# Hybrid decoder layer: block-sparse paged attention, gated spatial MLP and feed-forward

A Trainium2 kernel in Tile, and a series of changes to it. Each change is traced through the code, then its result is given.

The kernel runs one decoder layer over 256 prompt tokens and eight batches of four new tokens, with activations stored feature by token. Each `product` call streams weight blocks by DMA, splits them into two float32r parts and accumulates three matmuls per block into each of two PSUM banks of `acc`, which its `done` callback reads. For the new tokens, `scores` transposes cached key pages and multiplies them by `Q`, `softmax` keeps the three best past blocks plus the new tokens, and `values` multiplies the weights by cached value pages. The `weave` helper interleaves that cache work with the dense work in code order, one step at a time. Tile slots per tag and the tracked reads and writes of every tile order the engines, and SBUF pools on two sides open and close as the phases pass.

## The inputs

The reference program's inputs, by name, type and shape:

~~~text
x_prompt: float32 [1, 256, 2048]
x_sample: float32 [8, 4, 2048]
cache_k: float32 [1, 160, 128, 8, 128]
cache_v: float32 [1, 160, 128, 8, 128]
page_table: int32 [8, 16]
p_prompt: float32 [1, 1, 256, 256]
p_sample: float32 [1, 8, 4, 256]
g_pre_mix: float32 [1, 2048]
w_in: float32 [1, 2048, 5120]
g_vnorm: float32 [1, 1024]
w_spatial: float32 [1, 8, 128, 128]
b_spatial: float32 [1, 8, 128]
w_a_out: float32 [1, 1024, 2048]
w_b_out: float32 [1, 1024, 2048]
w_gate: float32 [1, 2048, 4096]
w_o: float32 [1, 2048, 2048]
g_post_mix: float32 [1, 2048]
g_pre_ffn: float32 [1, 2048]
w_ffn_in: float32 [1, 2048, 11264]
w_ffn_out: float32 [1, 5632, 2048]
g_post_ffn: float32 [1, 2048]
g_ple: float32 [1, 2048]
w_ple_gate: float32 [1, 2048, 2048]
w_ple: float32 [1, 256, 2048]
~~~

## The kernel

This version passes the check below.

~~~python
from contextlib import ExitStack
import numpy as np
import concourse.bass as bass
import concourse.tile as tile
from concourse import mybir
from concourse._compat import with_exitstack
F32 = mybir.dt.float32
F32R = mybir.dt.float32r
I32 = mybir.dt.int32
AF = mybir.ActivationFunctionType
ALU = mybir.AluOpType
AX = mybir.AxisListType
PSUM = bass.MemoryType.PSUM
D = 2048
KD = D // 128
SEQ = 256
NB = 8
NS = 4
PAST = 2048
PAGE = 128
NPG = PAST // PAGE
H = 8
HD = 128
TOPK = 3
BLK = 256
NBLK = PAST // BLK
NPOOL = 160
FF = 5632
PLE = 256
EPS = 1e-6
NEG = -1e30
T = SEQ + NB * NS
TS = NB * NS
SCALE = HD ** -0.5
GC = 256
QUADS = NPG // 4
WR, BIG, MAIN = 4, 3, 490.0
C_ID, C_G, C_OWN, C_L = 0, 128, 256, 256 + TS * NB
C_PERM = C_L + NBLK * NBLK
C_CAUS, C_COS, C_SIN = 0, 128, 128 + T
C_MIX = C_SIN + T
C_TRI, C_BD, C_R = 0, 128, 128 + NB
C_GM = C_R + TS
def constants():
    i = np.arange(128)
    t = np.arange(TS)
    part, h2, q = i // 8 % 4, i // 4 % 2, i % 4
    head = h2 * 4 + i // 32
    perm = np.zeros((128, C_PERM), np.float32)
    perm[:, C_ID:C_ID + 128] = np.eye(128)
    perm[:, C_G:C_G + 128] = (head[:, None] == head[None, :]) & (q[:, None] == q[None, :])
    for b in range(NB):
        ok = (part[:, None] == 0) & (t[None, :] // NS == b) & (t[None, :] % NS <= q[:, None])
        perm[:, C_OWN + b * TS:C_OWN + (b + 1) * TS] = np.where(ok, 0.0, NEG)
    n = np.arange(NBLK)
    perm[:, C_L:C_L + NBLK * NBLK] = (n[None, :] < n[:, None]).reshape(-1)
    c = np.zeros((128, C_MIX), np.float32)
    c[:, C_CAUS:C_CAUS + 128] = np.where(i[None, :] <= i[:, None], 0.0, NEG)
    m = np.zeros((128, C_GM), np.float32)
    m[:, C_TRI:C_TRI + 128] = (i[:, None] <= i[None, :])
    m[:TS, C_BD:C_BD + NB] = t[:, None] // NS == np.arange(NB)[None, :]
    m[:NS, C_R:C_R + TS] = np.arange(NS)[:, None] == t[None, :] % NS
    half = HD // 8
    e = (np.float32(-2.0) * np.arange(half, dtype=np.float32) / np.float32(2 * half)).astype(np.float32)
    freqs = np.power(np.float32(500000.0), e).astype(np.float32)
    pos = np.concatenate([np.arange(SEQ), PAST + t % NS]).astype(np.float32)
    ang = (pos[None, :] * freqs[:, None]).astype(np.float32)
    c[:2 * half, C_COS:C_COS + T] = np.tile(np.cos(ang), (2, 1))
    c[:2 * half, C_SIN:C_SIN + T] = np.concatenate([-np.sin(ang), np.sin(ang)])
    return perm, c, m
def drain(gen):
    for _ in gen:
        pass
def weave(a, ta, b, tb):
    pa = pb = 0.0
    while a or b:
        if a and (not b or pa * tb <= pb * ta):
            c = next(a, None)
            if c is None:
                a = None
            else:
                pa += c
                yield c
        else:
            c = next(b, None)
            if c is None:
                b = None
            else:
                pb += c
@with_exitstack
def tile_hybrid_step(ctx: ExitStack, tc: tile.TileContext, a: dict, o: list):
    nc = tc.nc
    y_p, y_s, kp_o, vp_o, ks_o, vs_o, gv_o = o
    perm = ctx.enter_context(tc.tile_pool(name="perm", bufs=1, side="left"))
    def pool(name, side):
        st = ExitStack()
        return st.enter_context(tc.tile_pool(name=name, bufs=1, side=side, reuse_waits="tile")), st
    p_h, end_h = pool("p_h", "left")
    p_kv, end_kv = pool("p_kv", "left")
    p_x0, end_x0 = pool("p_x0", "right")
    acc = ctx.enter_context(tc.tile_pool(name="acc", bufs=4, space=PSUM))
    aux = ctx.enter_context(tc.tile_pool(name="aux", bufs=3, space=PSUM))
    long = ctx.enter_context(tc.tile_pool(name="long", bufs=1, space=PSUM))
    cst = perm.tile([128, 128], F32, name="cst")
    nc.sync.dma_start(cst, a["c_perm"][:, :128])
    ident = cst
    x_tok = [p_x0.tile([128, D], F32, name=f"x{j}") for j in range(3)]
    xp = a["x_prompt"].rearrange("b s d -> (b s) d")
    xs = a["x_sample"].rearrange("b s d -> (b s) d")
    srcs = [(xp[0:128], 128), (xp[128:256], 128), (xs, TS)]
    for (src, n), t in zip(srcs, x_tok):
        nc.sync.dma_start(t[:n], src)
    gl = p_x0.tile([88, 128], F32, name="gl")
    for i, name in enumerate(["g_pre_mix", "g_post_mix", "g_pre_ffn", "g_post_ffn", "g_ple"]):
        nc.scalar.dma_start(gl[16 * i:16 * i + 16], a[name].rearrange("l (k p) -> (l k) p", p=128))
    nc.scalar.dma_start(gl[80:88], a["g_vnorm"].rearrange("l (k p) -> (l k) p", p=128))
    pt_sb = p_kv.tile([1, NB * NPG], I32, name="pt_sb")
    nc.scalar.dma_start(pt_sb, a["page_table"].rearrange("b n -> (b n)")[None, :])
    kcst = p_kv.tile([128, C_PERM - 128], F32, name="kcst")
    nc.scalar.dma_start(kcst, a["c_perm"][:, 128:])
    ones_d = perm.tile([128, 128], F32, name="ones_d")
    nc.vector.memset(ones_d, 1.0 / D)
    def bank(shape, name, pool=None, tag=None):
        return (pool or aux).tile(shape, F32, name=name, tag=tag or (pool or aux).name)
    gains = perm.tile([128, 88], F32, name="gains")
    gp = bank([128, 88], "gp")
    nc.tensor.transpose(gp, gl, ident[:88, :88])
    nc.vector.tensor_copy(gains, gp)
    g_pre, g_pm, g_pf, g_pof, g_pl, g_vn = (gains[:, 16 * i:min(16 * i + 16, 88)] for i in range(6))
    def rstd_of(dst, ms):
        nc.vector.tensor_scalar(dst, ms, EPS, None, op0=ALU.add)
        nc.vector.reciprocal(dst, dst)
        nc.scalar.activation(dst, dst, AF.Sqrt)
    hh = p_h.tile([128, KD, T], F32R, name="hh")
    hl = p_h.tile([128, KD, T], F32R, name="hl")
    for j, ((_, n), t) in enumerate(zip(srcs, x_tok)):
        st = p_x0.tile([128, 3], F32, name="st", bufs=3)
        for c in range(2):
            junk = perm.tile([128, 1024], F32, name="junk", tag="wl", bufs=3)
            nc.scalar.activation(junk[:n], t[:n, c * 1024:c * 1024 + 1024], AF.Square, accum_out=st[:n, c:c + 1])
        nc.vector.tensor_tensor(st[:n, 2:3], st[:n, 0:1], st[:n, 1:2], ALU.add)
        nc.vector.tensor_scalar(st[:n, 2:3], st[:n, 2:3], 1.0 / D, None, op0=ALU.mult)
        rstd_of(st[:n, 2:3], st[:n, 2:3])
        nc.vector.tensor_scalar(t[:n], t[:n], st[:n, 2:3], None, op0=ALU.mult)
    for k in range(KD):
        pt = bank([128, T], "pt")
        for j, ((_, n), t) in enumerate(zip(srcs, x_tok)):
            nc.tensor.transpose(pt[:, j * 128:j * 128 + n], t[:n, k * 128:k * 128 + 128], ident[:n, :n])
        nc.scalar.activation(hh[:, k], pt, AF.Copy, scale=g_pre[:, k:k + 1])
        nc.vector.scalar_tensor_tensor(hl[:, k], pt, g_pre[:, k:k + 1], hh[:, k], op0=ALU.mult, op1=ALU.subtract)
    end_x0.close()
    p_a, end_a = pool("p_a", "right")
    cm = p_a.tile([128, C_MIX], F32, name="cm")
    nc.scalar.dma_start(cm, a["c_mix"])
    def product(w, c0, ks, part, done, name):
        accs = [bank([128, T], f"{name}{t}", acc) for t in range(2)]
        n = len(ks)
        for k0 in range(0, n, 4):
            m = min(4, n - k0)
            raw = perm.tile([128, 4, GC], F32, name="wr", bufs=WR)
            r0 = ks[k0] * 128
            nc.sync.dma_start(raw[:, :m], w[r0:r0 + m * 128, c0:c0 + GC].rearrange("(k p) c -> p k c", p=128))
            wh = perm.tile([128, 4, GC], F32R, name="wh", bufs=3)
            wl = perm.tile([128, 4, GC], F32R, name="wl", tag="wl", bufs=3)
            nc.scalar.copy(wh[:, :m], raw[:, :m])
            nc.vector.tensor_tensor(wl[:, :m], raw[:, :m], wh[:, :m], ALU.subtract)
            for i in range(m):
                k = k0 + i
                xh, xl = part(k)
                for t in range(2):
                    c = slice(t * 128, t * 128 + 128)
                    nc.tensor.matmul(accs[t], wh[:, i, c], xh, start=k == 0, stop=False)
                    nc.tensor.matmul(accs[t], wh[:, i, c], xl, start=False, stop=False)
                    nc.tensor.matmul(accs[t], wl[:, i, c], xh, start=False, stop=k == n - 1)
            yield 0.74 * m
        done(accs)
        yield 0.0
    K16, K8 = list(range(16)), list(range(8))
    def hpart(k):
        return hh[:, k], hl[:, k]
    w_in = a["w_in"].rearrange("l k c -> (l k) c")
    w_gate = a["w_gate"].rearrange("l k c -> (l k) c")
    A = p_h.tile([128, H, T], F32, name="A")
    qT = A
    kT = p_a.tile([128, H, T], F32, name="kT")
    v_tok = p_a.tile([128, 2, H * HD], F32, name="v_tok")
    vo = p_kv.tile([TS, H * HD], F32, name="vo")
    cos = cm[:32, C_COS:C_COS + T][:, None, :].to_broadcast([32, 2, T])
    sin = cm[:32, C_SIN:C_SIN + T][:, None, :].to_broadcast([32, 2, T])
    swap = [(i + 16) % 32 for i in range(32)]
    def rope(dst, accs, h):
        for t in range(2):
            nc.scalar.copy(dst[:, h + t], accs[t])
        r = p_a.tile([32, 2, T], F32, name="rope", bufs=1)
        nc.vector.stream_shuffle(r, dst[:32, h:h + 2], swap)
        nc.vector.tensor_tensor(r, r, sin, ALU.mult)
        nc.vector.tensor_tensor(dst[:32, h:h + 2], dst[:32, h:h + 2], cos, ALU.mult)
        nc.vector.tensor_tensor(dst[:32, h:h + 2], dst[:32, h:h + 2], r, ALU.add)
    def to_tokens(src, dst, dst_s):
        pt = bank([128, 3, 128], "tt")
        for j in range(3):
            n = 128 if j < 2 else TS
            nc.tensor.transpose(pt[:n, j], src[:, j * 128:j * 128 + n], ident)
        nc.scalar.copy(dst, pt[:, 0:2])
        nc.vector.tensor_copy(dst_s, pt[:TS, 2])
    def rows(out_p):
        return out_p.rearrange("l b (j p) h d -> p (l b j) (h d)", p=128)
    def q_gen():
        for g in range(4):
            yield from product(w_in, g * GC, K16, hpart, lambda x, g=g: rope(qT, x, 2 * g), "q")
    qs = p_kv.tile([128, H, TS], F32, name="qs")
    ko = p_kv.tile([128, H, TS], F32, name="ko")
    def k_gen():
        def done(x, h):
            rope(kT, x, h)
            c = p_a.tile([128, 2, GC], F32, name="k_tok", bufs=2)
            cs = p_a.tile([TS, GC], F32, name="ks_tok", bufs=2)
            for t in range(2):
                to_tokens(kT[:, h + t], c[:, :, t * 128:t * 128 + 128], cs[:, t * 128:t * 128 + 128])
            nc.gpsimd.dma_start(rows(kp_o)[:, :, h * HD:h * HD + GC], c)
            nc.gpsimd.dma_start(ks_o.rearrange("l b s h d -> (l b s) (h d)")[:, h * HD:h * HD + GC], cs)
        for g in range(4):
            yield from product(w_in, H * HD + g * GC, K16, hpart, lambda x, g=g: done(x, 2 * g), "k")
        nc.gpsimd.tensor_copy(ko, kT[:, :, SEQ:])
    def v_gen():
        def done(x, h):
            for t in range(2):
                vT = p_a.tile([128, T], F32, name="vT", bufs=2)
                nc.scalar.copy(vT, x[t])
                c = slice((h + t) * HD, (h + t) * HD + HD)
                to_tokens(vT, v_tok[:, :, c], vo[:, c])
        for g in range(4):
            yield from product(w_in, 2 * H * HD + g * GC, K16, hpart, lambda x, g=g: done(x, 2 * g), "v")
        nc.gpsimd.dma_start(rows(vp_o), v_tok)
        nc.gpsimd.dma_start(vs_o.rearrange("l b s h d -> (l b s) (h d)"), vo)
    caus = cm[:, C_CAUS:C_CAUS + 128]
    def softmax2(s, n):
        st = p_a.tile([128, 4], F32, name="sm2", bufs=2)
        nc.vector.tensor_reduce(st[:, 0:2], s, axis=AX.X, op=ALU.max)
        nc.vector.tensor_tensor(s, s, st[:, 0:2][:, :, None].to_broadcast([128, 2, n]), ALU.subtract)
        nc.scalar.activation(s, s, AF.Exp)
        nc.vector.tensor_reduce(st[:, 2:4], s, axis=AX.X, op=ALU.add)
        nc.vector.reciprocal(st[:, 2:4], st[:, 2:4])
        nc.vector.tensor_tensor(s, s, st[:, 2:4][:, :, None].to_broadcast([128, 2, n]), ALU.mult)
    def prompt_gen():
        for h in range(0, H, 2):
            p0 = p_a.tile([128, 2, 128], F32, name="p0", bufs=1)
            p1 = p_a.tile([128, 2, 256], F32, name="p1", bufs=1)
            cb = caus[:, None, :].to_broadcast([128, 2, 128])
            s0 = bank([128, 2, 128], "s0")
            s1 = bank([128, 2, 256], "s1")
            for t in range(2):
                nc.tensor.matmul(s0[:, t], qT[:, h + t, 0:128], kT[:, h + t, 0:128], start=True, stop=True)
            for t in range(2):
                nc.tensor.matmul(s1[:, t], qT[:, h + t, 128:256], kT[:, h + t, 0:256], start=True, stop=True)
            nc.vector.scalar_tensor_tensor(p0, s0, SCALE, cb, op0=ALU.mult, op1=ALU.add)
            nc.scalar.activation(p1[:, :, 0:128], s1[:, :, 0:128], AF.Copy, scale=SCALE)
            nc.vector.scalar_tensor_tensor(p1[:, :, 128:256], s1[:, :, 128:256], SCALE, cb, op0=ALU.mult, op1=ALU.add)
            softmax2(p0, 128)
            softmax2(p1, 256)
            yield 2.8
            for t in range(2):
                tp = bank([128, 3, 128], "tp")
                nc.tensor.transpose(tp[:, 0], p0[:, t], ident)
                nc.tensor.transpose(tp[:, 1], p1[:, t, 0:128], ident)
                nc.tensor.transpose(tp[:, 2], p1[:, t, 128:256], ident)
                pT = p_a.tile([128, 3, 128], F32, name="pT", bufs=1)
                nc.vector.tensor_copy(pT, tp)
                ov = bank([128, 256], "ov")
                v0 = v_tok[:, 0, (h + t) * 128:(h + t + 1) * 128]
                v1 = v_tok[:, 1, (h + t) * 128:(h + t + 1) * 128]
                nc.tensor.matmul(ov[:, 0:128], v0, pT[:, 0], start=True, stop=True)
                nc.tensor.matmul(ov[:, 128:256], v0, pT[:, 1], start=True, stop=False)
                nc.tensor.matmul(ov[:, 128:256], v1, pT[:, 2], start=False, stop=True)
                nc.scalar.copy(A[:, h + t, 0:SEQ], ov)
            yield 2.0
    w_b = a["w_b_out"].rearrange("l k c -> (l k) c")
    late = {}
    def gmlp_gen():
        p_bb, late["end_bb"] = pool("p_bb", "right")
        p_g, end_g = pool("p_g", "right")
        late["p_bb"] = p_bb
        gm = p_g.tile([128, C_GM], F32, name="gm")
        nc.sync.dma_start(gm, a["c_gm"])
        wsp = p_g.tile([128, H, 128], F32, name="wsp", tag="vn")
        nc.sync.dma_start(wsp, a["w_spatial"].rearrange("l g t s -> t (l g) s"))
        brow = p_g.tile([H, 128], F32, name="brow")
        nc.sync.dma_start(brow, a["b_spatial"].rearrange("l g t -> (l g) t"))
        wst = p_g.tile([128, H, 128], F32, name="wst")
        tri = gm[:, C_TRI:C_TRI + 128][:, None, :].to_broadcast([128, 4, 128])
        for g in range(0, H, 4):
            tp = bank([128, 4, 128], "wt")
            for t in range(4):
                nc.tensor.transpose(tp[:, t], wsp[:, g + t], ident)
            nc.vector.tensor_tensor(wst[:, g:g + 4], tp, tri, ALU.mult)
        w4 = p_g.tile([NS, H, NS], F32, name="w4")
        nc.vector.tensor_copy(w4, wst[:NS, :, :NS])
        rp = bank([TS, H, NS], "rp")
        nc.tensor.matmul(rp, gm[:NS, C_R:C_R + TS], w4, start=True, stop=True)
        wr = p_g.tile([TS, H, NS], F32, name="w4r")
        nc.vector.tensor_copy(wr, rp)
        bd = p_g.tile([TS, H, NB, NS], F32, name="bd")
        for g in range(H):
            nc.vector.tensor_tensor(bd[:, g], wr[:, g][:, None, :].to_broadcast([TS, NB, NS]),
                                    gm[:TS, C_BD:C_BD + NB][:, :, None].to_broadcast([TS, NB, NS]), ALU.mult)
        bs = p_g.tile([H, NB, NS], F32, name="bs")
        nc.vector.tensor_copy(bs, brow[:, :NS][:, None, :].to_broadcast([H, NB, NS]))
        yield 2.0
        vg = p_bb.tile([128, H, T], F32, name="vg", tag="bb")
        st = p_g.tile([128, T], F32, name="lnst")
        s2 = p_g.tile([128, T], F32, name="lns2")
        def done_vg(x, h):
            for t in range(2):
                nc.scalar.activation(vg[:, h + t], x[t], AF.Gelu_apprx_tanh)
        for g in range(4):
            yield from product(w_in, 3 * H * HD + H * 128 + g * GC, K16, hpart, lambda x, g=g: done_vg(x, 2 * g), "g")
        def mean(src):
            ps = bank([128, T], "lnp")
            nc.tensor.matmul(ps, ones_d, src, start=True, stop=True)
            return ps
        nc.vector.tensor_reduce(st, vg.rearrange("p g t -> p t g"), axis=AX.X, op=ALU.add)
        m = mean(st)
        nc.scalar.mul(st, m, float(D // (H * 128)))
        nc.vector.tensor_tensor(vg, vg, st[:, None, :].to_broadcast([128, H, T]), ALU.subtract)
        for g in range(H):
            sq = p_g.tile([128, T], F32, name="lnsq", bufs=2)
            nc.scalar.activation(s2 if g == 0 else sq, vg[:, g], AF.Square)
            if g:
                nc.vector.tensor_tensor(s2, s2, sq, ALU.add)
        m = mean(s2)
        nc.scalar.mul(s2, m, float(D // (H * 128)))
        rstd_of(s2, s2)
        yield 2.0
        vn = p_g.tile([128, 2, H * 128], F32, name="vn", tag="vn")
        vns = p_g.tile([TS, H * 128], F32, name="vns")
        for g in range(H):
            nc.vector.scalar_tensor_tensor(vg[:, g], vg[:, g], g_vn[:, g:g + 1], s2, op0=ALU.mult, op1=ALU.mult)
            c = slice(g * 128, g * 128 + 128)
            to_tokens(vg[:, g], vn[:, :, c], vns[:, c])
            if g % 2:
                yield 0.8
        nc.gpsimd.dma_start(gv_o.rearrange("l b s c -> (l b s) c"), vns)
        bb = p_bb.tile([128, 2, H, T], F32R, name="bhl", tag="bb")
        late["bb"] = bb
        def sel(g):
            return ident[:H, g:g + 1].to_broadcast([H, 128])
        def done_u(x, h):
            for t in range(2):
                g = h + t
                u = p_g.tile([128, T], F32, name="u", bufs=2)
                nc.scalar.activation(u, x[t], AF.Gelu_apprx_tanh)
                sp = bank([128, T], "sp")
                for c in range(2):
                    cs = slice(c * 128, c * 128 + 128)
                    nc.tensor.matmul(sp[:, cs], vn[:, c, g * 128:g * 128 + 128], wst[:, g], start=True, stop=False)
                    nc.tensor.matmul(sp[:, cs], sel(g), brow, start=False, stop=True)
                nc.tensor.matmul(sp[:, SEQ:], vns[:, g * 128:g * 128 + 128], bd[:, g].rearrange("p b s -> p (b s)"),
                                 start=True, stop=False)
                nc.tensor.matmul(sp[:, SEQ:], sel(g), bs.rearrange("p b s -> p (b s)"), start=False, stop=True)
                nc.vector.tensor_tensor(u, u, sp, ALU.mult)
                nc.scalar.copy(bb[:, 0, g], u)
                nc.vector.tensor_tensor(bb[:, 1, g], u, bb[:, 0, g], ALU.subtract)
        for g in range(4):
            yield from product(w_in, 3 * H * HD + g * GC, K16, hpart, lambda x, g=g: done_u(x, 2 * g), "u")
        end_g.close()
    def gate_gen():
        p_t, late["end_t"] = pool("p_t", "right")
        late["p_t"] = p_t
        tb = p_t.tile([128, KD, T], F32, name="tb")
        bb = late["bb"]
        def done_b(x, g):
            for t in range(2):
                nc.scalar.copy(tb[:, 2 * g + t], x[t])
        def done_g(x, g):
            for t in range(2):
                m = 2 * g + t
                sg = p_t.tile([128, T], F32, name="sg", bufs=4)
                nc.scalar.activation(sg, x[t], AF.Sigmoid)
                nc.vector.tensor_tensor(tb[:, m], tb[:, m], sg, ALU.mult)
        def done_a(x, g):
            for t in range(2):
                nc.scalar.activation(ta[:, 2 * g + t], x[t], AF.Sigmoid)
        for g in range(8):
            yield from product(w_b, g * GC, K8, lambda k: (bb[:, 0, k], bb[:, 1, k]), lambda x, g=g: done_b(x, g), "b")
        ta = late["p_bb"].tile([128, KD, T], F32, name="ta", tag="bb")
        late["ta"], late["tb"] = ta, tb
        for g in range(8):
            yield from product(w_gate, D + g * GC, K16, hpart, lambda x, g=g: done_g(x, g), "gb")
        for g in range(8):
            yield from product(w_gate, g * GC, K16, hpart, lambda x, g=g: done_a(x, g), "ga")
    def main_gen():
        yield from v_gen()
        yield from prompt_gen()
        end_a.close()
        yield from gmlp_gen()
        yield from gate_gen()
    ck = a["cache_k"].rearrange("l n p h d -> (l n) p (h d)")
    cv = a["cache_v"].rearrange("l n p h d -> (l n) p (h d)")
    same = kcst[:, C_G - 128:C_G]
    own = kcst[:, C_OWN - 128:C_OWN - 128 + NB * TS].rearrange("p (b t) -> p b t", t=TS)
    before = kcst[:, C_L - 128:C_L - 128 + NBLK * NBLK].rearrange("p (n m) -> p n m", m=NBLK)
    inv = p_kv.tile([128, NB], F32, name="inv")
    qr = p_kv.tile([128, 4, H, TS], F32, name="qr")
    qb = [p_kv.tile([128, 32, 32], F32, name=f"qb{i}") for i in range(2)]
    qo = [p_kv.tile([128, H, 32], F32, name=f"qo{i}") for i in range(2)]
    mx = [p_kv.tile([128, 32], F32, name=f"mx{i}") for i in range(2)]
    P = [None] * NB
    issued = []
    def page_loads(src, b, t, dsts):
        with ExitStack() as st:
            if len(issued) >= 4:
                st.enter_context(tc.issue_after(issued[-4].ins))
            r = nc.sync.value_load(pt_sb[0:1, b * NPG + t:b * NPG + t + 1], min_val=0, max_val=NPOOL - 1)
        pg = src[bass.ds(r, 1)]
        for dst, view in dsts:
            d = nc.sync.dma_start(dst, view(pg))
        issued.append(d)
    def q_parts():
        for t in qb + qo + mx:
            nc.gpsimd.memset(t, 0.0)
        spread = p_kv.tile([128, 4, 4, 32], F32, name="spread", tag="page", bufs=3)
        nc.vector.tensor_copy(spread, ident.rearrange("p (d i) -> p d i", i=32)[:, :, None, :].to_broadcast([128, 4, 4, 32]))
        for half in range(2):
            ps = bank([128, 2, H, TS], "qrp")
            for i in range(2):
                dq = 2 * half + i
                nc.tensor.matmul(ps[:, i], spread[:, dq].rearrange("p a i -> p (a i)"),
                                 qs, start=True, stop=True)
            nc.scalar.copy(qr[:, 2 * half:2 * half + 2], ps)
    def pages(s):
        return s[:, :PAST // 4].rearrange("p (n j t) -> p n t j", t=4, j=32)
    def scores(b):
        Q = qb[b % 2].rearrange("p (h d g) c -> p h d g c", h=2, d=4)
        for part in range(4):
            r = slice(32 * part, 32 * part + 32)
            for h2 in range(2):
                c = 8 * part + 4 * h2
                nc.gpsimd.tensor_copy(Q[r, h2, :, :, c:c + 4], qr[r, :, 4 * h2:4 * h2 + 4, b * NS:b * NS + NS])
        sp = bank([128, NPG, 32], "scores", long)
        for quad in range(QUADS):
            kt = [p_kv.tile([128, 4, 512], F32, name="kt", tag="big", bufs=BIG) for _ in range(2)]
            for t in range(4):
                raw = p_kv.tile([128, H * HD], F32, name="page", bufs=3)
                page_loads(ck, b, 4 * quad + t, [(raw, lambda pg: pg.rearrange("o p c -> (o p) c"))])
                for h2 in range(2):
                    nc.vector.transpose(kt[h2][:, t], raw[:, 512 * h2:512 * h2 + 512])
                if t < 3:
                    yield 1.0
            for h2 in range(2):
                for dq in range(4):
                    for g in range(4):
                        nc.tensor.matmul(sp[32 * g:32 * g + 32, 4 * quad:4 * quad + 4], Q[:, h2, dq, g],
                                         kt[h2][:, :, 128 * g + 32 * dq:128 * g + 32 * dq + 32],
                                         start=h2 == 0 and dq == 0, stop=h2 == 1 and dq == 3)
            yield 1.0
        P[b] = p_kv.tile([128, PAST // 4 + TS], F32, name=f"P{b}")
        nc.scalar.activation(pages(P[b]), sp.rearrange("p (n t) j -> p n t j", t=4), AF.Copy, scale=SCALE)
    def softmax(b):
        s = P[b]
        w = qo[b % 2].rearrange("p (h g) c -> p h g c", h=2)
        q4 = qs[:, :, b * NS:b * NS + NS].rearrange("p (h g) q -> p h g q", h=2)
        for h2 in range(2):
            nc.gpsimd.tensor_copy(w[:, h2, :, 4 * h2:4 * h2 + 4], q4[:, h2])
        op = bank([128, TS], "own")
        for h2 in range(2):
            for g in range(4):
                nc.tensor.matmul(op[32 * g:32 * g + 32], w[:, h2, g], ko[:, 4 * h2 + g], start=h2 == 0, stop=h2 == 1)
        so = s[:, PAST // 4:]
        nc.vector.scalar_tensor_tensor(so, op, SCALE, own[:, b], op0=ALU.mult, op1=ALU.add)
        gp = p_kv.tile([128, QUADS, 4], F32, name="gpage", bufs=2)
        nc.vector.tensor_reduce(gp, pages(s), axis=AX.X, op=ALU.add)
        g = p_kv.tile([128, NBLK], F32, name="gate", bufs=2)
        nc.vector.tensor_reduce(g, gp.rearrange("p n (u v) -> p (n u) v", v=2), axis=AX.X, op=ALU.add)
        gs = bank([128, NBLK], "gsum")
        nc.tensor.matmul(gs, same, g, start=True, stop=True)
        nc.vector.tensor_copy(g, gs)
        gn = g[:, :, None].to_broadcast([128, NBLK, NBLK])
        gm = g[:, None, :].to_broadcast([128, NBLK, NBLK])
        gt = p_kv.tile([128, NBLK, NBLK], F32, name="gt")
        ge = p_kv.tile([128, NBLK, NBLK], F32, name="ge")
        nc.vector.tensor_tensor(gt, gm, gn, ALU.is_gt)
        nc.vector.tensor_tensor(ge, gm, gn, ALU.is_equal)
        nc.vector.tensor_tensor(ge, ge, before, ALU.mult)
        nc.vector.tensor_tensor(gt, gt, ge, ALU.add)
        pen = p_kv.tile([128, NBLK], F32, name="pen", bufs=2)
        nc.vector.tensor_reduce(pen, gt, axis=AX.X, op=ALU.add)
        nc.vector.tensor_scalar(gp.rearrange("p n (u v) -> p (n u) v", v=2), pen[:, :, None].to_broadcast([128, NBLK, 2]),
                                float(TOPK) - 0.5, NEG, op0=ALU.is_gt, op1=ALU.mult)
        nc.vector.tensor_tensor(pages(s), pages(s), gp[:, :, :, None].to_broadcast([128, QUADS, 4, 32]), ALU.add)
        m = mx[b % 2]
        nc.vector.tensor_reduce(m[:, 0:1], s, axis=AX.X, op=ALU.max)
        mt = p_kv.tile([128, 32], F32, name="mt", bufs=2)
        nc.vector.transpose(mt, m)
        mr = p_kv.tile([128, 8], F32, name="mr", bufs=2)
        nc.vector.tensor_reduce(mr, mt.rearrange("p (a k) -> p k a", k=8), axis=AX.X, op=ALU.max)
        nc.vector.tensor_scalar(mt.rearrange("p (a k) -> p a k", k=8), mr[:, None, :].to_broadcast([128, 4, 8]),
                                -1.0, None, op0=ALU.mult)
        nm = p_kv.tile([128, 32], F32, name="nm", bufs=2)
        nc.vector.transpose(nm, mt)
        rs = p_kv.tile([128, 1], F32, name="rs", bufs=2)
        nc.scalar.activation(s, s, AF.Exp, bias=nm[:, 0:1], accum_out=rs)
        rp = bank([128, 1], "rsum")
        nc.tensor.matmul(rp, same, rs, start=True, stop=True)
        nc.vector.reciprocal(inv[:, b:b + 1], rp)
    def weights_T(b):
        t = p_kv.tile([128, 1024], F32, name="pt", tag="page", bufs=3)
        pp = bank([128, QUADS, 128], "ptp")
        for quad in range(QUADS):
            nc.tensor.transpose(pp[:, quad], P[b][:, quad * 128:quad * 128 + 128], ident)
        po = bank([TS, 128], "pop")
        nc.tensor.matmul(po, P[b][:, PAST // 4:], ident, start=True, stop=True)
        nc.scalar.copy(t[:, 0:512], pp.rearrange("p n r -> p (n r)"))
        nc.scalar.copy(t[:TS, 512:640], po)
        nc.gpsimd.memset(t[:, 640:896], 0.0)
        return t
    def values(b, t):
        pT = t[:, 0:512].rearrange("p (n r) -> p n r", r=128)
        oa = bank([128, 2, HD], "values", long)
        vv = vo.rearrange("p (h g d) -> p h g d", h=2, d=HD)
        for g in range(4):
            nc.tensor.matmul(oa[32 * g:32 * g + 8], t[:TS, 512 + 32 * g:512 + 32 * g + 8], vv[:, :, g],
                             start=True, stop=False)
        for quad in range(QUADS):
            vt = [p_kv.tile([128, 2, H * HD], F32, name="vt", tag="big", bufs=BIG) for _ in range(2)]
            for i in range(4):
                page_loads(cv, b, 4 * quad + i, [
                    (vt[half][i::4], lambda pg, half=half: pg[:, half * 64:half * 64 + 64].rearrange(
                        "o (a j) c -> j (o a) c", j=32)) for half in range(2)])
                if i < 3:
                    yield 1.0
            for part in range(4):
                v = vt[part // 2][:, part % 2].rearrange("p (h g d) -> p h g d", h=2, d=HD)
                for g in range(4):
                    nc.tensor.matmul(oa[32 * g:32 * g + 8], pT[:, quad, 32 * g + 8 * part:32 * g + 8 * part + 8],
                                     v[:, :, g], start=False, stop=quad == QUADS - 1 and part == 3)
            yield 1.0
        ob = t[:, 640:896].rearrange("p (h d) -> p h d", h=2)
        for g in range(4):
            r = slice(32 * g, 32 * g + 8)
            if g % 2:
                nc.scalar.activation(ob[r], oa[r], AF.Copy, scale=inv[r, b:b + 1])
            else:
                nc.vector.tensor_scalar(ob[r], oa[r], inv[r, b:b + 1], None, op0=ALU.mult)
        at = bank([128, H, NS], "at")
        for h2 in range(2):
            pick = ident.rearrange("p (g r) -> p g r", r=32)[:, :, 4 * h2:4 * h2 + 4]
            nc.tensor.matmul(at[:, 4 * h2:4 * h2 + 4], ob[:, h2], pick, start=True, stop=True)
        nc.vector.tensor_copy(A[:, :, SEQ + b * NS:SEQ + b * NS + NS], at)
    def cache_gen():
        for b in range(NB):
            yield from scores(b)
            if b:
                softmax(b - 1)
        softmax(NB - 1)
        t = weights_T(0)
        for b in range(NB):
            nxt = weights_T(b + 1) if b < NB - 1 else None
            yield from values(b, t)
            t = nxt
    drain(q_gen())
    nc.gpsimd.tensor_copy(qs, qT[:, :, SEQ:])
    drain(k_gen())
    q_parts()
    drain(weave(main_gen(), MAIN, cache_gen(), 256.0))
    end_kv.close()
    ta, tb = late["ta"], late["tb"]
    p_ab, end_ab = pool("p_ab", "right")
    ah = p_ab.tile([128, H, T], F32R, name="ah")
    al = p_ab.tile([128, H, T], F32R, name="al")
    nc.scalar.copy(ah, A)
    nc.vector.tensor_tensor(al, A, ah, ALU.subtract)
    end_h.close()
    p_x, _x = pool("p_x", "left")
    x1 = p_x.tile([128, KD, T], F32, name="x1")
    p_m, end_m = pool("p_m", "left")
    mh = p_m.tile([128, KD, T], F32R, name="mh")
    ml = p_m.tile([128, KD, T], F32R, name="ml")
    mo_f = p_m.tile([128, KD, T], F32, name="mo_f")
    w_a = a["w_a_out"].rearrange("l k c -> (l k) c")
    def mix_gen():
        for g in range(8):
            def done(x):
                for t in range(2):
                    m = 2 * g + t
                    nc.vector.tensor_tensor(ta[:, m], ta[:, m], x[t], ALU.mult)
                    nc.vector.tensor_tensor(ta[:, m], ta[:, m], tb[:, m], ALU.add)
                    nc.scalar.copy(mh[:, m], ta[:, m])
                    nc.vector.tensor_tensor(ml[:, m], ta[:, m], mh[:, m], ALU.subtract)
            yield from product(w_a, g * GC, K8, lambda k: (ah[:, k], al[:, k]), done, "a")
    drain(mix_gen())
    end_ab.close()
    late["end_t"].close()
    late["end_bb"].close()
    p_xt, end_xt = pool("p_xt", "left")
    for c in range(4):
        xc = [p_xt.tile([128, 512], F32, name=f"xc{j}", bufs=2) for j in range(3)]
        for (src, n), t in zip(srcs, xc):
            nc.sync.dma_start(t[:n], src[:, c * 512:c * 512 + 512])
        for k in range(4):
            pt = bank([128, T], "pt")
            for j, ((_, n), t) in enumerate(zip(srcs, xc)):
                nc.tensor.transpose(pt[:, j * 128:j * 128 + n], t[:n, k * 128:k * 128 + 128], ident[:n, :n])
            nc.vector.tensor_copy(x1[:, 4 * c + k], pt)
    w_o = a["w_o"].rearrange("l k c -> (l k) c")
    p_n, end_n = pool("p_n", "right")
    ssq = {}
    def add_square(key, src):
        if key not in ssq:
            ssq[key] = p_n.tile([128, T], F32, name=f"ssq_{key}", tag="ssq", bufs=2)
            nc.scalar.activation(ssq[key], src, AF.Square)
        else:
            q = p_n.tile([128, T], F32, name="sq", bufs=3)
            nc.scalar.activation(q, src, AF.Square)
            nc.gpsimd.tensor_tensor(ssq[key], ssq[key], q, ALU.add)
    def norm_of(key):
        ps = bank([128, T], "nrm")
        nc.tensor.matmul(ps, ones_d, ssq[key], start=True, stop=True)
        r = p_n.tile([128, T], F32, name=f"r_{key}", tag="rstd", bufs=3)
        rstd_of(r, ps)
        return r
    def wo_done(x, g):
        for t in range(2):
            nc.scalar.copy(mo_f[:, 2 * g + t], x[t])
            add_square("mo", mo_f[:, 2 * g + t])
    for g in range(8):
        drain(product(w_o, g * GC, K16, lambda k: (mh[:, k], ml[:, k]), lambda x, g=g: wo_done(x, g), "o"))
    p_z, end_z = pool("p_z", "right")
    zh = p_z.tile([128, KD, T], F32R, name="zh")
    zl = p_z.tile([128, KD, T], F32R, name="zl")
    def residual(src, rstd, g_post, g_next, key):
        for m in range(KD):
            nc.vector.scalar_tensor_tensor(src[:, m], src[:, m], g_post[:, m:m + 1], rstd, op0=ALU.mult, op1=ALU.mult)
            nc.vector.tensor_tensor(x1[:, m], x1[:, m], src[:, m], ALU.add)
            nc.scalar.activation(zh[:, m], x1[:, m], AF.Copy, scale=g_next[:, m:m + 1])
            nc.vector.scalar_tensor_tensor(zl[:, m], x1[:, m], g_next[:, m:m + 1], zh[:, m],
                                           op0=ALU.mult, op1=ALU.subtract)
            add_square(key, x1[:, m])
    residual(mo_f, norm_of("mo"), g_pm, g_pf, "x1")
    end_xt.close()
    end_m.close()
    r2 = norm_of("x1")
    w_fi = a["w_ffn_in"].rearrange("l k c -> (l k) c")
    w_fo = a["w_ffn_out"].rearrange("l k c -> (l k) c")
    HT = FF // 128 // 2
    p_f, end_f = pool("p_f", "left")
    dh = p_f.tile([128, HT, T], F32R, name="dh", tag="dh")
    dl = p_f.tile([128, HT, T], F32R, name="dl")
    fo = p_f.tile([128, KD, T], F32, name="fo")
    def zpart(k):
        return zh[:, k], zl[:, k]
    for half in range(2):
        for g in range(HT // 2):
            c0 = half * HT * 128 + g * GC
            sg = [p_f.tile([128, T], F32, name="fs", bufs=4) for _ in range(2)]
            def done_a(x):
                for t in range(2):
                    nc.vector.tensor_tensor(sg[t], x[t], r2, ALU.mult)
                    nc.scalar.activation(sg[t], sg[t], AF.Silu)
                    nc.vector.tensor_tensor(sg[t], sg[t], r2, ALU.mult)
            def done_g(x):
                for t in range(2):
                    m = 2 * g + t
                    nc.vector.tensor_tensor(sg[t], sg[t], x[t], ALU.mult)
                    nc.scalar.copy(dh[:, m], sg[t])
                    nc.vector.tensor_tensor(dl[:, m], sg[t], dh[:, m], ALU.subtract)
            drain(product(w_fi, c0, K16, zpart, done_a, "fa"))
            drain(product(w_fi, FF + c0, K16, zpart, done_g, "fg"))
        def fo_done(x, g):
            for t in range(2):
                m = 2 * g + t
                if half == 0:
                    nc.scalar.copy(fo[:, m], x[t])
                else:
                    nc.vector.tensor_tensor(fo[:, m], fo[:, m], x[t], ALU.add)
                    add_square("fo", fo[:, m])
        ks = list(range(half * HT, half * HT + HT))
        for g in range(8):
            drain(product(w_fo, g * GC, ks, lambda k: (dh[:, k], dl[:, k]), lambda x, g=g: fo_done(x, g), "f"))
    pp_ = a["p_prompt"].rearrange("l b s c -> (l b s) c")
    ps_ = a["p_sample"].rearrange("l b s c -> (l b s) c")
    psrc = [(pp_[0:128], 128), (pp_[128:256], 128), (ps_, TS)]
    p_tok = [p_n.tile([128, PLE], F32, name=f"ptok{j}") for j in range(3)]
    for (src, n), t in zip(psrc, p_tok):
        nc.sync.dma_start(t[:n], src)
    ph = p_n.tile([128, 2, T], F32R, name="ph")
    pl = p_n.tile([128, 2, T], F32R, name="pl")
    for k in range(2):
        pt = bank([128, T], "pt")
        for j, ((_, n), t) in enumerate(zip(psrc, p_tok)):
            nc.tensor.transpose(pt[:, j * 128:j * 128 + n], t[:n, k * 128:k * 128 + 128], ident[:n, :n])
        nc.scalar.copy(ph[:, k], pt)
        nc.vector.tensor_tensor(pl[:, k], pt, ph[:, k], ALU.subtract)
    w_ple = a["w_ple"].rearrange("l k c -> (l k) c")
    w_pg = a["w_ple_gate"].rearrange("l k c -> (l k) c")
    le = p_f.tile([128, KD, T], F32, name="le", tag="dh")
    def le_done(x, g):
        for t in range(2):
            nc.scalar.copy(le[:, 2 * g + t], x[t])
    for g in range(8):
        drain(product(w_ple, g * GC, [0, 1], lambda k: (ph[:, k], pl[:, k]), lambda x, g=g: le_done(x, g), "le"))
    residual(fo, norm_of("fo"), g_pof, g_pl, "x2")
    r3 = norm_of("x2")
    outs = [y_p.rearrange("b s d -> (b s) d")[0:128], y_p.rearrange("b s d -> (b s) d")[128:256],
            y_s.rearrange("b s d -> (b s) d")]
    def pg_done(x, g):
        for t in range(2):
            m = 2 * g + t
            gt = p_f.tile([128, T], F32, name="pgt", tag="fs", bufs=4)
            nc.vector.tensor_tensor(gt, x[t], r3, ALU.mult)
            nc.scalar.activation(gt, gt, AF.Sigmoid)
            nc.vector.tensor_tensor(gt, gt, le[:, m], ALU.mult)
            nc.vector.tensor_tensor(x1[:, m], x1[:, m], gt, ALU.add)
        if g % 2 == 0:
            return
        for j in range(3):
            n = 128 if j < 2 else TS
            pt = bank([128, 512], "yt")
            for i in range(4):
                nc.tensor.transpose(pt[:n, i * 128:i * 128 + 128], x1[:, 2 * g - 2 + i, j * 128:j * 128 + n], ident)
            yt = p_n.tile([128, 512], F32, name="yt", bufs=3)
            nc.scalar.copy(yt[:n], pt[:n])
            nc.sync.dma_start(outs[j][:, (g // 2) * 512:(g // 2) * 512 + 512], yt[:n])
    for g in range(8):
        drain(product(w_pg, g * GC, K16, zpart, lambda x, g=g: pg_done(x, g), "pg"))
    for end in (end_f, _x, end_z, end_n):
        end.close()
_INS = ["x_prompt", "x_sample", "cache_k", "cache_v", "page_table", "p_prompt", "p_sample", "g_pre_mix", "w_in",
        "g_vnorm", "w_spatial", "b_spatial", "w_a_out", "w_b_out", "w_gate", "w_o", "g_post_mix", "g_pre_ffn",
        "w_ffn_in", "w_ffn_out", "g_post_ffn", "g_ple", "w_ple_gate", "w_ple"]
_OUTS = [(1, SEQ, D), (NB, NS, D), (1, 1, SEQ, H, HD), (1, 1, SEQ, H, HD), (1, NB, NS, H, HD), (1, NB, NS, H, HD),
         (1, NB, NS, H * 128)]
def kernel(**inputs):
    import concourse.bacc as _bacc
    from concourse.bass_utils import run_bass_kernel_spmd as _run
    nc = _bacc.Bacc("TRN2", target_bir_lowering=False, num_devices=1)
    c_perm, c_mix, c_gm = constants()
    given = {n: np.ascontiguousarray(inputs[n]) for n in _INS} | {"c_perm": c_perm, "c_mix": c_mix, "c_gm": c_gm}
    arrays, args = {}, {}
    for name, v in given.items():
        arrays[f"in_{name}"] = v
        args[name] = nc.dram_tensor(f"in_{name}", v.shape, mybir.dt.from_np(v.dtype), kind="ExternalInput").ap()
    outs = [nc.dram_tensor(f"out_{i}", s, F32, kind="ExternalOutput").ap() for i, s in enumerate(_OUTS)]
    with tile.TileContext(nc) as tc:
        tile_hybrid_step(tc, args, outs)
    r = _run(nc, [arrays], core_ids=[0])
    return tuple(r.results[0][f"out_{i}"] for i in range(len(_OUTS)))
~~~

## The check

Each version is built for the chip and then run in the instruction-level simulator with its race detector on. The run must end, and the outputs must be finite and agree with the reference within bounds. A version can fail by a data race (a PSUM bank conflict among them), a semaphore race, a deadlock, NaN or inf, wrong values, a read of memory that it has not written, or a refusal by the build. The simulator fills memory that was never written with NaN and refuses most reads of bytes that still belong to an earlier tile. Tile gives a tile its slot at its first write; tiles of one tag take their slots in the order in which the code first writes them, while other ready work may be reordered; a deadlock over slots is found when the kernel is built.

## Change 1, to the kernel above

~~~diff
--- before.py
+++ after.py
@@ -34,7 +34,7 @@
 SCALE = HD ** -0.5
 GC = 256
 QUADS = NPG // 4
-WR, BIG, MAIN = 4, 3, 490.0
+WR, BIG, PG, PT, AUX, MAIN = 4, 4, 3, 1, 2, 440.0
 C_ID, C_G, C_OWN, C_L = 0, 128, 256, 256 + TS * NB
 C_PERM = C_L + NBLK * NBLK
 C_CAUS, C_COS, C_SIN = 0, 128, 128 + T
@@ -98,9 +98,9 @@
     p_h, end_h = pool("p_h", "left")
     p_kv, end_kv = pool("p_kv", "left")
     p_x0, end_x0 = pool("p_x0", "right")
-    acc = ctx.enter_context(tc.tile_pool(name="acc", bufs=4, space=PSUM))
-    aux = ctx.enter_context(tc.tile_pool(name="aux", bufs=3, space=PSUM))
-    long = ctx.enter_context(tc.tile_pool(name="long", bufs=1, space=PSUM))
+    acc = ctx.enter_context(tc.tile_pool(name="acc", bufs=6 - AUX, space=PSUM))
+    aux = ctx.enter_context(tc.tile_pool(name="aux", bufs=AUX, space=PSUM))
+    long = ctx.enter_context(tc.tile_pool(name="long", bufs=2, space=PSUM))
     cst = perm.tile([128, 128], F32, name="cst")
     nc.sync.dma_start(cst, a["c_perm"][:, :128])
     ident = cst
@@ -389,7 +389,6 @@
         for g in range(8):
             yield from product(w_gate, g * GC, K16, hpart, lambda x, g=g: done_a(x, g), "ga")
     def main_gen():
-        yield from v_gen()
         yield from prompt_gen()
         end_a.close()
         yield from gmlp_gen()
@@ -418,7 +417,7 @@
     def q_parts():
         for t in qb + qo + mx:
             nc.gpsimd.memset(t, 0.0)
-        spread = p_kv.tile([128, 4, 4, 32], F32, name="spread", tag="page", bufs=3)
+        spread = p_kv.tile([128, 4, 4, 32], F32, name="spread", tag="page", bufs=PG)
         nc.vector.tensor_copy(spread, ident.rearrange("p (d i) -> p d i", i=32)[:, :, None, :].to_broadcast([128, 4, 4, 32]))
         for half in range(2):
             ps = bank([128, 2, H, TS], "qrp")
@@ -440,7 +439,7 @@
         for quad in range(QUADS):
             kt = [p_kv.tile([128, 4, 512], F32, name="kt", tag="big", bufs=BIG) for _ in range(2)]
             for t in range(4):
-                raw = p_kv.tile([128, H * HD], F32, name="page", bufs=3)
+                raw = p_kv.tile([128, H * HD], F32, name="page", bufs=PG)
                 page_loads(ck, b, 4 * quad + t, [(raw, lambda pg: pg.rearrange("o p c -> (o p) c"))])
                 for h2 in range(2):
                     nc.vector.transpose(kt[h2][:, t], raw[:, 512 * h2:512 * h2 + 512])
@@ -453,7 +452,7 @@
                                          kt[h2][:, :, 128 * g + 32 * dq:128 * g + 32 * dq + 32],
                                          start=h2 == 0 and dq == 0, stop=h2 == 1 and dq == 3)
             yield 1.0
-        P[b] = p_kv.tile([128, PAST // 4 + TS], F32, name=f"P{b}")
+        P[b] = p_kv.tile([128, PAST // 4 + TS], F32, name=f"P{b}", tag="P", bufs=3)
         nc.scalar.activation(pages(P[b]), sp.rearrange("p (n t) j -> p n t j", t=4), AF.Copy, scale=SCALE)
     def softmax(b):
         s = P[b]
@@ -503,7 +502,7 @@
         nc.tensor.matmul(rp, same, rs, start=True, stop=True)
         nc.vector.reciprocal(inv[:, b:b + 1], rp)
     def weights_T(b):
-        t = p_kv.tile([128, 1024], F32, name="pt", tag="page", bufs=3)
+        t = p_kv.tile([128, 896], F32, name="pt", bufs=PT)
         pp = bank([128, QUADS, 128], "ptp")
         for quad in range(QUADS):
             nc.tensor.transpose(pp[:, quad], P[b][:, quad * 128:quad * 128 + 128], ident)
@@ -546,22 +545,33 @@
             pick = ident.rearrange("p (g r) -> p g r", r=32)[:, :, 4 * h2:4 * h2 + 4]
             nc.tensor.matmul(at[:, 4 * h2:4 * h2 + 4], ob[:, h2], pick, start=True, stop=True)
         nc.vector.tensor_copy(A[:, :, SEQ + b * NS:SEQ + b * NS + NS], at)
+    def by_fours(gens):
+        while gens:
+            for g in list(gens):
+                for _ in range(4):
+                    if next(g, None) is None:
+                        gens.remove(g)
+                        break
+                    yield 1.0
+    def first_gen():
+        for b in range(2):
+            yield from scores(b)
+            softmax(b)
     def cache_gen():
         for b in range(NB):
-            yield from scores(b)
-            if b:
-                softmax(b - 1)
-        softmax(NB - 1)
-        t = weights_T(0)
-        for b in range(NB):
-            nxt = weights_T(b + 1) if b < NB - 1 else None
-            yield from values(b, t)
-            t = nxt
+            t = weights_T(b)
+            gens = [values(b, t)]
+            if b + 2 < NB:
+                gens.append(scores(b + 2))
+            yield from by_fours(gens)
+            if b + 2 < NB:
+                softmax(b + 2)
     drain(q_gen())
     nc.gpsimd.tensor_copy(qs, qT[:, :, SEQ:])
     drain(k_gen())
     q_parts()
-    drain(weave(main_gen(), MAIN, cache_gen(), 256.0))
+    drain(weave(v_gen(), 47.0, first_gen(), 32.0))
+    drain(weave(main_gen(), MAIN, cache_gen(), 224.0))
     end_kv.close()
     ta, tb = late["ta"], late["tb"]
     p_ab, end_ab = pool("p_ab", "right")
~~~

The change interleaves `values(b)` with `scores(b + 2)` through `by_fours`, weaves `v_gen` with the first two batches, and resizes the pools and tags to match. Two things are to be checked: whether `P[b + 2]` finds one of the three `P` slots released before its first write, and whether the `kt` and `vt` tiles take the four `big` slots in an order that always frees the next pair.

`first_gen` writes `P[0]` and `P[1]` at the ends of its two `scores` calls. In trip `b` of `cache_gen`, `weights_T(b)` holds the last reads of `P[b]`: four transposes into `pp` and one matmul into `po`. `values` reads `t` and not `P[b]`. `P[b + 2]` is first written by the `AF.Copy` activation after the sixteen yields of `scores(b + 2)`. In trip 0 it takes the third slot; from trip 1 on it takes that of `P[b - 1]`, whose last reads stand in the trip before. Every `P` tile finds a slot.

`values` and `scores` both yield four times a quad, so `by_fours` emits a `vt` pair, a `kt` pair, a `vt` pair, a `kt` pair. Each pair is consumed by matmuls ahead of its quad's fourth yield, so with four slots a third pair follows the last reads of the first. Those matmuls need `oa` and `sp` live together, and `long` has two banks for them. No read that frees a pair stands behind the pair that needs its slots.

Verdict: it passes the check.

Result: the version passed the check.

## Change 2, on top of change 1

~~~diff
--- before.py
+++ after.py
@@ -34,7 +34,7 @@
 SCALE = HD ** -0.5
 GC = 256
 QUADS = NPG // 4
-WR, BIG, PG, PT, AUX, MAIN = 4, 4, 3, 1, 2, 440.0
+WR, BIG, PG, PT, MAIN = 4, 4, 3, 1, 440.0
 C_ID, C_G, C_OWN, C_L = 0, 128, 256, 256 + TS * NB
 C_PERM = C_L + NBLK * NBLK
 C_CAUS, C_COS, C_SIN = 0, 128, 128 + T
@@ -98,9 +98,9 @@
     p_h, end_h = pool("p_h", "left")
     p_kv, end_kv = pool("p_kv", "left")
     p_x0, end_x0 = pool("p_x0", "right")
-    acc = ctx.enter_context(tc.tile_pool(name="acc", bufs=6 - AUX, space=PSUM))
-    aux = ctx.enter_context(tc.tile_pool(name="aux", bufs=AUX, space=PSUM))
-    long = ctx.enter_context(tc.tile_pool(name="long", bufs=2, space=PSUM))
+    acc = ctx.enter_context(tc.tile_pool(name="acc", bufs=4, space=PSUM))
+    aux = ctx.enter_context(tc.tile_pool(name="aux", bufs=3, space=PSUM))
+    long = ctx.enter_context(tc.tile_pool(name="long", bufs=1, space=PSUM))
     cst = perm.tile([128, 128], F32, name="cst")
     nc.sync.dma_start(cst, a["c_perm"][:, :128])
     ident = cst
@@ -389,6 +389,7 @@
         for g in range(8):
             yield from product(w_gate, g * GC, K16, hpart, lambda x, g=g: done_a(x, g), "ga")
     def main_gen():
+        yield from v_gen()
         yield from prompt_gen()
         end_a.close()
         yield from gmlp_gen()
~~~

The change writes the PSUM pool sizes as literals, giving `acc` four banks, `aux` three and `long` one, and puts `v_gen` back at the head of `main_gen`. Two things are to be checked: whether `oa` of `values` and `sp` of `scores` are never both live in `long`, and whether a `v_gen` run inside `main_gen` leaves `vo` and `v_tok` right for all their readers.

`long` has one slot. In trip 0 of `cache_gen`, `values(0)` first writes `oa` with the `vo` matmuls ahead of its quad loop, and the `ob` writes after quad 3 read it last. `scores(2)` first writes `sp` at the end of its quad 0, which `by_fours` places after one quad of `values`. So `sp` waits for `oa`.

Tag `big` closes the circle. Its pairs are first written in the order `vt` 0, `kt` 0, `vt` 1, `kt` 1, `vt` 2. Matmuls into `oa` free the first two `vt` pairs. Only matmuls into `sp` free the two `kt` pairs, so these hold four slots of four. `vt` 2 waits for `kt`, `kt` for `sp`, `sp` for `oa`, and `oa` for quads 2 and 3 of `values`.

`v_gen` now runs twice, beside `first_gen` and again in `main_gen` ahead of `prompt_gen`. The second run rewrites `vo` and `v_tok` with the same products, so their readers are served. Trip 0 still never ends, and `weights_T(1)` waits for the only `pt` slot.

Verdict: it deadlocks.

Result: the version deadlocked.

~~~text
DeadlockException: Deadlock detected!
Tile pt_4103 (needed by I-4113, InstMemset from kernel.py::514) is waiting for a slot of tag 'pt' (without tag= or offset=, a tile's tag is its name) of pool 'p_kv' (bufs=1); all of that tag's slots are held by pt_2746.
Tile scores_2892 (needed by I-3025, InstMatmult from kernel.py::452) is waiting for a slot of tag 'long' of pool 'long' (bufs=1); all of that tag's slots are held by values_2757.
Tile vt_3403 (needed by I-3414, InstDMACopy from kernel.py::416) is waiting for a slot of tag 'big' of pool 'p_kv' (bufs=4); all of that tag's slots are held by kt_2893, kt_2894, kt_3209, kt_3210.
Tile g0_4695 (needed by I-4703, InstMatmult from kernel.py::172) is waiting for a slot of tag 'acc' of pool 'acc' (bufs=4); all of that tag's slots are held by g0_4222, g0_4481, g1_4223, g1_4482.
[cut]
~~~

## Change 3, to the kernel above

~~~diff
--- before.py
+++ after.py
@@ -453,7 +453,7 @@
                                          kt[h2][:, :, 128 * g + 32 * dq:128 * g + 32 * dq + 32],
                                          start=h2 == 0 and dq == 0, stop=h2 == 1 and dq == 3)
             yield 1.0
-        P[b] = p_kv.tile([128, PAST // 4 + TS], F32, name=f"P{b}")
+        P[b] = p_kv.tile([128, PAST // 4 + TS], F32, name=f"P{b}", tag="P", bufs=3)
         nc.scalar.activation(pages(P[b]), sp.rearrange("p (n t) j -> p n t j", t=4), AF.Copy, scale=SCALE)
     def softmax(b):
         s = P[b]
~~~

The change gives all the `P[b]` tiles one tag, `P`, with three slots in place of a tag for each batch. Two things are to be checked: whether each `P[b]` that `scores` writes can get a slot in the order `cache_gen` runs, and whether `weights_T(b)` reads bytes that still belong to `P[b]`.

`cache_gen` runs all eight `scores` calls before `t = weights_T(0)`. `scores(0)` to `scores(2)` fill the three slots of tag `P`. `P[3]` is first written by the `AF.Copy` activation that ends `scores(3)`, and it needs `P[0]` released. The last reads of `P[0]` are the transposes and the `po` matmul of `weights_T(0)`, which the code places behind `softmax(7)`.

Those reads cannot move ahead. They write `pp` and `po`, tiles of tag `aux`, and tiles of one tag are first written in code order. `gs` of `softmax(3)` comes earlier in `aux`, and it needs `g`, reduced from `P[3]`. So `P[3]` waits for `P[0]`, `P[0]` for `pp`, `pp` for `gs`, and `gs` for `P[3]`. Meanwhile `sp` of `scores(3)` keeps the one `long` slot, because only the blocked activation reads it, so `scores(4)` stops with its `kt` and `raw` tiles held.

`weights_T(b)` is itself an accessor of `P[b]`, and a slot is released only after all accessors. It can read no other tile's bytes; that same rule keeps the three slots full.

Verdict: it deadlocks.

Result: the version deadlocked.

~~~text
DeadlockException: Deadlock detected!
Tile P3_4278 (needed by I-4279, InstActivation from kernel.py::457) is waiting for a slot of tag 'P' of pool 'p_kv' (bufs=3); all of that tag's slots are held by P0_2087, P1_2769, P2_3505.
Tile scores_4330 (needed by I-4445, InstMatmult from kernel.py::452) is waiting for a slot of tag 'long' of pool 'long' (bufs=1); all of that tag's slots are held by scores_3557.
Tile page_4604 (needed by I-4614, InstDMACopy from kernel.py::416) is waiting for a slot of tag 'page' (without tag= or offset=, a tile's tag is its name) of pool 'p_kv' (bufs=3); all of that tag's slots are held by page_4509, page_4522, page_4591.
Tile kt_4508 (needed by I-4521, InstStreamTranspose from kernel.py::446) is waiting for a slot of tag 'big' of pool 'p_kv' (bufs=3); all of that tag's slots are held by kt_4331, kt_4332, kt_4507.
[cut]
~~~

## Change 4, on top of change 1

~~~diff
--- before.py
+++ after.py
@@ -34,7 +34,7 @@
 SCALE = HD ** -0.5
 GC = 256
 QUADS = NPG // 4
-WR, BIG, PG, PT, AUX, MAIN = 4, 4, 3, 1, 2, 440.0
+WR, BIG, PG, PT, AUX, MAIN = 4, 4, 3, 1, 3, 440.0
 C_ID, C_G, C_OWN, C_L = 0, 128, 256, 256 + TS * NB
 C_PERM = C_L + NBLK * NBLK
 C_CAUS, C_COS, C_SIN = 0, 128, 128 + T
@@ -417,7 +417,7 @@
     def q_parts():
         for t in qb + qo + mx:
             nc.gpsimd.memset(t, 0.0)
-        spread = p_kv.tile([128, 4, 4, 32], F32, name="spread", tag="page", bufs=PG)
+        spread = p_kv.tile([128, 4, 4, 32], F32, name="spread", tag="page", bufs=3)
         nc.vector.tensor_copy(spread, ident.rearrange("p (d i) -> p d i", i=32)[:, :, None, :].to_broadcast([128, 4, 4, 32]))
         for half in range(2):
             ps = bank([128, 2, H, TS], "qrp")
~~~

The change sets `AUX` to 3, which moves one PSUM bank from `acc` to `aux`, and writes the `bufs` of `spread` as a literal 3. Two things are to be checked: whether successive `product` calls, each holding two `accs`, can proceed with three `acc` slots, and whether `spread` and `raw` ask for the same `bufs` under tag `page`.

`acc` gets 6 - 3 = 3 banks, `aux` 3 and `long` 2; the Trainium skill's page "PSUM — Partial Sum Buffer" gives 8 per partition. The two `accs` of a `product` call are 288 fp32 each, 1152 bytes, so one bank each. One `product` is open at a time, and its `done(accs)` precedes the first matmul of the next. The next `accs[0]` takes the third bank, and its `accs[1]` takes the bank of the previous `accs[0]` after the read in `done`. Readers such as `nc.scalar.copy(dst[:, h + t], accs[t])` write SBUF and need no `acc` bank, so they never wait for the later call. Three slots suffice.

`raw` is named `page`, which makes that its tag, and `spread` has `tag="page"`. `raw` asks for `PG`, which is 3, and `spread` for the literal 3, so the tag has three slots of 4 KiB. `spread` is last read by the `qrp` matmuls in `q_parts`, before any `raw`. Each `raw` is freed by its two transposes.

Verdict: it passes the check.

Result: the version passed the check.

## Change 5, on top of change 4

~~~diff
--- before.py
+++ after.py
@@ -417,7 +417,7 @@
     def q_parts():
         for t in qb + qo + mx:
             nc.gpsimd.memset(t, 0.0)
-        spread = p_kv.tile([128, 4, 4, 32], F32, name="spread", tag="page", bufs=3)
+        spread = p_kv.tile([128, 4, 4, 32], F32, name="spread", tag="page", bufs=PG)
         nc.vector.tensor_copy(spread, ident.rearrange("p (d i) -> p d i", i=32)[:, :, None, :].to_broadcast([128, 4, 4, 32]))
         for half in range(2):
             ps = bank([128, 2, H, TS], "qrp")
@@ -502,7 +502,7 @@
         nc.tensor.matmul(rp, same, rs, start=True, stop=True)
         nc.vector.reciprocal(inv[:, b:b + 1], rp)
     def weights_T(b):
-        t = p_kv.tile([128, 896], F32, name="pt", bufs=PT)
+        t = p_kv.tile([128, 1024], F32, name="pt", tag="page", bufs=3)
         pp = bank([128, QUADS, 128], "ptp")
         for quad in range(QUADS):
             nc.tensor.transpose(pp[:, quad], P[b][:, quad * 128:quad * 128 + 128], ident)
~~~

The change moves the `pt` tile of `weights_T` from its own tag to the three-slot tag `page`, widens it to 1024 columns, and sizes `spread` by `PG`. Two things are to be checked: whether the `raw` tiles of `scores(b + 2)` can get `page` slots while `values(b)` holds `t`, and whether every tile of tag `page` asks for the same `bufs`.

`t` of `weights_T(b)` is first written before any `raw` of `scores(b + 2)` and takes one of three `page` slots. Two stay in the free pool. Each of the sixteen `raw` tiles of `scores(b + 2)` is read only by the two `nc.vector.transpose` calls right after its load, so these tiles turn over in the two slots. `values(b)` loads its pages into `big` and asks for no `page` slot; its `vt` pairs alternate in `big` with `kt` pairs whose `raw` pages keep turning over, so it can finish. Its last read of `t`, the `at` matmuls on `ob`, is traced before `weights_T(b + 1)` writes the next `t`, and all earlier `raw` tiles have their last reads before that too.

`t` asks for `bufs=3`, while `spread` and `raw` ask for `PG`, which is 3, so the tag has one count. At 1024 columns `t` is 4 KiB, the size of `raw`, and the slot does not grow. A slot reused from `raw` holds old data, but `nc.gpsimd.memset(t[:, 640:896], 0.0)` clears the `ob` region, columns 0 to 511 are written whole, and columns 512 to 639 are read only on `:TS`, where `po` is copied.

Verdict: it passes the check.

Result: the version passed the check.

## Change 6, on top of change 1

~~~diff
--- before.py
+++ after.py
@@ -34,7 +34,7 @@
 SCALE = HD ** -0.5
 GC = 256
 QUADS = NPG // 4
-WR, BIG, PG, PT, AUX, MAIN = 4, 4, 3, 1, 2, 440.0
+WR, BIG, PG, PT, AUX, MAIN = 4, 4, 3, 1, 3, 440.0
 C_ID, C_G, C_OWN, C_L = 0, 128, 256, 256 + TS * NB
 C_PERM = C_L + NBLK * NBLK
 C_CAUS, C_COS, C_SIN = 0, 128, 128 + T
@@ -439,7 +439,7 @@
         for quad in range(QUADS):
             kt = [p_kv.tile([128, 4, 512], F32, name="kt", tag="big", bufs=BIG) for _ in range(2)]
             for t in range(4):
-                raw = p_kv.tile([128, H * HD], F32, name="page", bufs=PG)
+                raw = p_kv.tile([128, H * HD], F32, name="page", bufs=3)
                 page_loads(ck, b, 4 * quad + t, [(raw, lambda pg: pg.rearrange("o p c -> (o p) c"))])
                 for h2 in range(2):
                     nc.vector.transpose(kt[h2][:, t], raw[:, 512 * h2:512 * h2 + 512])
~~~

The change sets `AUX` to 3, so that `acc` and `aux` have three PSUM banks each, and writes the `bufs` of `raw` in `scores` as a literal 3. Two things are to be checked: whether `raw` and `spread` agree on the slots of tag `page`, and whether `product` can allocate its two `accs` from three banks while the previous pair is being read.

`raw` carries the name `page`, which is its tag, and now asks for the literal 3. `spread` asks for `PG` under `tag="page"`, and `PG` is 3. The tag therefore has three slots of 4 KiB, the size of `raw`; `spread` fills 2 KiB of one. `spread` is last read by the matmuls into `ps` in `q_parts`, which stand before the first `scores` call. Each `raw` is then released by its two transposes into `kt`. The two requests agree.

`acc` has 6 - 3 = 3 banks, `aux` 3 and `long` 2, which fills the 8 PSUM banks. A `product` writes two `accs` of 1152 bytes, one bank apiece, and calls `done(accs)` before a later `product` issues its first matmul. While one pair is being read, the next `accs[0]` uses the third bank. Its `accs[1]` waits for the read of the previous `accs[0]`, and that read, for example `nc.scalar.copy(vT, x[t])`, writes SBUF and depends on no later `acc` tile. The wait always ends. The widest uses of `aux`, `s0` with `s1` and `pp` with `po`, need two banks of its three.

Verdict: it passes the check.

Result: the version passed the check.

## Change 7, on top of change 1

~~~diff
--- before.py
+++ after.py
@@ -34,7 +34,7 @@
 SCALE = HD ** -0.5
 GC = 256
 QUADS = NPG // 4
-WR, BIG, PG, PT, AUX, MAIN = 4, 4, 3, 1, 2, 440.0
+WR, BIG, PG, PT, MAIN = 4, 4, 3, 1, 440.0
 C_ID, C_G, C_OWN, C_L = 0, 128, 256, 256 + TS * NB
 C_PERM = C_L + NBLK * NBLK
 C_CAUS, C_COS, C_SIN = 0, 128, 128 + T
@@ -98,9 +98,9 @@
     p_h, end_h = pool("p_h", "left")
     p_kv, end_kv = pool("p_kv", "left")
     p_x0, end_x0 = pool("p_x0", "right")
-    acc = ctx.enter_context(tc.tile_pool(name="acc", bufs=6 - AUX, space=PSUM))
-    aux = ctx.enter_context(tc.tile_pool(name="aux", bufs=AUX, space=PSUM))
-    long = ctx.enter_context(tc.tile_pool(name="long", bufs=2, space=PSUM))
+    acc = ctx.enter_context(tc.tile_pool(name="acc", bufs=4, space=PSUM))
+    aux = ctx.enter_context(tc.tile_pool(name="aux", bufs=3, space=PSUM))
+    long = ctx.enter_context(tc.tile_pool(name="long", bufs=1, space=PSUM))
     cst = perm.tile([128, 128], F32, name="cst")
     nc.sync.dma_start(cst, a["c_perm"][:, :128])
     ident = cst
~~~

The change drops `AUX` and writes the PSUM pool sizes as literals, with four banks for `acc`, three for `aux` and one for `long`. Two things are to be checked: whether `sp` of `scores(b + 2)` can get its `long` slot while `by_fours` interleaves it with `values(b)`, and whether `kt` tiles release their `big` slots in time for the later `vt` tiles.

`oa` and `sp` are both made with pool `long`, which now has one slot. In trip 0 of `cache_gen`, `by_fours` steps `values(0)` through quad 0 first, so the `vo` matmuls give `oa` that slot. `oa` is released only after the `ob` writes behind quad 3. The first matmuls of `scores(2)` into `sp` come straight after quad 0 of `values(0)`, so `sp` waits for three more quads of `values(0)`.

The four `big` slots first hold `vt` and `kt` of quad 0. The `vt` pair is read by matmuls into `oa` and leaves; `vt` of quad 1 takes its place and leaves too, and `kt` of quad 1 follows. `raw` pages still flow, since the transposes into `kt` need no `sp`. Now two `kt` pairs hold four slots of four, and only matmuls into `sp` read them. `vt` of quad 2 is next in the tag's order and finds none.

The circle is closed: `vt` waits for `kt`, `kt` for `sp`, `sp` for `oa`, and `oa` for `vt` of quads 2 and 3. `weights_T(1)` waits behind it for the single `pt` slot.

Verdict: it deadlocks.

Result: the version deadlocked.

~~~text
DeadlockException: Deadlock detected!
Tile pt_4081 (needed by I-4091, InstMemset from kernel.py::513) is waiting for a slot of tag 'pt' (without tag= or offset=, a tile's tag is its name) of pool 'p_kv' (bufs=1); all of that tag's slots are held by pt_2739.
Tile scores_2894 (needed by I-2996, InstMatmult from kernel.py::451) is waiting for a slot of tag 'long' of pool 'long' (bufs=1); all of that tag's slots are held by values_2750.
Tile vt_3391 (needed by I-3402, InstDMACopy from kernel.py::415) is waiting for a slot of tag 'big' of pool 'p_kv' (bufs=4); all of that tag's slots are held by kt_2895, kt_2896, kt_3215, kt_3216.
[cut]
~~~

## Change 8, on top of change 1

~~~diff
--- before.py
+++ after.py
@@ -452,7 +452,7 @@
                                          kt[h2][:, :, 128 * g + 32 * dq:128 * g + 32 * dq + 32],
                                          start=h2 == 0 and dq == 0, stop=h2 == 1 and dq == 3)
             yield 1.0
-        P[b] = p_kv.tile([128, PAST // 4 + TS], F32, name=f"P{b}", tag="P", bufs=3)
+        P[b] = p_kv.tile([128, PAST // 4 + TS], F32, name=f"P{b}")
         nc.scalar.activation(pages(P[b]), sp.rearrange("p (n t) j -> p n t j", t=4), AF.Copy, scale=SCALE)
     def softmax(b):
         s = P[b]
~~~

The change removes the shared three-slot tag from the `P[b]` tiles, so that each batch has a tile under its own name. Two things are to be checked: whether `softmax(b)` and `weights_T(b)` still reach the tile that `scores(b)` wrote, and whether `p_kv` with eight `P` tiles, four `big` slots and `pt` fits in SBUF beside the other open pools.

`scores(b)` stores its tile in the list entry `P[b]`; `softmax(b)` takes `s = P[b]` and `weights_T(b)` slices `P[b]`. Without a `tag` the name `P{b}` is the tag, so there are eight tags of one slot each, and every reader reaches the tile of its own batch.

Each `P` tile is 544 fp32, 2.125 KiB per partition, so eight take 17 KiB where three slots took 6.4. In KiB, `p_kv` is `big` 32, `P` 17, `page` 12, `qb` 8, `qr` 4, `vo` 4, `pt` 3.5 and small tiles 7.9, or 88.4. With `perm` 41.3 and `p_h` 45 the left side is 174.75, against the 208 or so that the Trainium skill's page "SBUF — State Buffer" calls usable.

`p_x0`, about 24.6, fits and is closed before `p_a` opens. `p_a` needs `kT` 9, `v_tok` 8, `k_tok` 4, `cm` 2.75, `rope` and `vT` 2.25 each, `ks_tok` and `p1` 2 each, `pT` 1.5, `p0` 1 and `sm2`, or 34.8. The sum is 209.6. `p_bb` with `p_g` would overflow too, but `p_a` is opened first.

Verdict: the build refuses it.

Result: the version was refused by the build.

~~~text
ValueError: Not enough space for pool "p_a" with 34.8125 kb per partition, max_allocated=0 in MemoryType.SB. There was 33.09375 kb per partition left
  Pool allocated at kernel.py:97
  line 754, in kernel: tile_hybrid_step(tc, args, outs)
~~~
